# A change to a kernel

A Trainium2 kernel in raw Bass for eight cores. Each change is traced through the code before it is run; then its result is given, and at the end why.

## The inputs

From the reference program:

~~~python
D_MODEL = 1024
BATCH = 1
SEQ = 1024
DEPTH = 1
SSM_EXPAND = 2
SSM_D_INNER = SSM_EXPAND * D_MODEL
SSM_HEAD_DIM = 64
SSM_HEADS = SSM_D_INNER // SSM_HEAD_DIM
SSM_GROUPS = 8
SSM_STATE = 128
SSM_CONV = 4
SSM_CHUNK = 256
SSM_XBC = SSM_D_INNER + 2 * SSM_GROUPS * SSM_STATE
SC_WIDTH = D_MODEL
SC_CONV = 3
D_IN_PROJ = SSM_D_INNER + SSM_XBC + SSM_HEADS + 4 * SC_WIDTH
SPLIT_Z = SSM_D_INNER
SPLIT_XBC = SPLIT_Z + SSM_XBC
SPLIT_DT = SPLIT_XBC + SSM_HEADS
SPLIT_SCB = SPLIT_DT + SC_WIDTH
SPLIT_SCC = SPLIT_SCB + SC_WIDTH
SPLIT_SCX = SPLIT_SCC + SC_WIDTH
N_BRANCH = 2
DN_ALPHA = (2 * DEPTH) ** 0.25
DN_BETA = (8 * DEPTH) ** -0.25
LN_EPS = 1e-5
RMS_EPS = 1e-5
DT_MIN = 1e-3
DT_MAX = 1e-1
kernel_name = "hybrid_ssd_shortconv_gated_merge"
_drawn_inputs = setup_inputs
def setup_inputs(seed: int = 0) -> dict:
    key = jax.random.key(seed)
    ks = jax.random.split(key, 20)
    f32 = jnp.float32
    nrm = lambda k, shape, sc: jax.random.normal(k, shape, f32) * sc
    u_dt = jax.random.uniform(ks[7], (DEPTH, SSM_HEADS), f32)
    dt0 = jnp.exp(u_dt * (math.log(DT_MAX) - math.log(DT_MIN)) + math.log(DT_MIN))
    dt_bias = dt0 + jnp.log(-jnp.expm1(-dt0))
    return {
        "x": nrm(ks[0], (BATCH, SEQ, D_MODEL), 1.0),
        "c": nrm(ks[1], (BATCH, D_MODEL), 1.0),
        "w_mod": nrm(ks[2], (DEPTH, D_MODEL, 3 * D_MODEL), 0.5 * D_MODEL ** -0.5),
        "b_mod": nrm(ks[3], (DEPTH, 3 * D_MODEL), 0.01),
        "w_in": nrm(ks[4], (DEPTH, D_MODEL, D_IN_PROJ), D_MODEL ** -0.5),
        "conv_ssm_w": nrm(ks[5], (DEPTH, SSM_CONV, SSM_XBC), SSM_CONV ** -0.5),
        "conv_ssm_b": nrm(ks[6], (DEPTH, SSM_XBC), 0.01),
        "dt_bias": dt_bias,
        "a_log": jnp.log(jax.random.uniform(ks[8], (DEPTH, SSM_HEADS), f32, 1.0, 16.0)),
        "d_skip": 1.0 + nrm(ks[9], (DEPTH, SSM_HEADS), 0.1),
        "ssm_norm_w": 1.0 + nrm(ks[10], (DEPTH, SSM_D_INNER), 0.1),
        "conv_sc_w": nrm(ks[11], (DEPTH, SC_CONV, SC_WIDTH), SC_CONV ** -0.5),
        "w_branch_a": nrm(ks[12], (DEPTH, SSM_D_INNER, D_MODEL), DN_BETA * SSM_D_INNER ** -0.5),
        "w_branch_b": nrm(ks[13], (DEPTH, SC_WIDTH, D_MODEL), DN_BETA * SC_WIDTH ** -0.5),
        "w_gate": nrm(ks[14], (DEPTH, D_MODEL, N_BRANCH * D_MODEL), D_MODEL ** -0.5),
        "b_gate": nrm(ks[15], (DEPTH, N_BRANCH * D_MODEL), 0.01),
        "w_out": nrm(ks[16], (DEPTH, D_MODEL, D_MODEL), DN_BETA * D_MODEL ** -0.5),
        "ln_g": 1.0 + nrm(ks[17], (DEPTH, D_MODEL), 0.1),
        "ln_b": nrm(ks[18], (DEPTH, D_MODEL), 0.01),
    }
def setup_inputs(seed=0):
    import zlib
    import numpy as np
    out = dict(_drawn_inputs(seed))
    spreads = {}
    factors = {'b_mod': 8.0,
     'conv_ssm_b': 8.0,
     'd_skip': 8.0,
     'ssm_norm_w': 6.386,
     'b_gate': 30.065,
     'ln_b': 5.848}
    for name, (base, spread) in spreads.items():
        noise = np.random.default_rng([zlib.crc32(name.encode()), seed]).standard_normal(out[name].shape)
        drawn = base * np.exp(spread * noise) if base else spread * noise
        out[name] = __import__('jax').numpy.asarray(drawn.astype(out[name].dtype))
    for name, factor in factors.items():
        out[name] = (out[name] * factor).astype(out[name].dtype)
    return out
~~~

## The kernel

This version passes the check below. Parts that the changes do not touch are left out, as marked.

~~~python
import numpy as np
import concourse.bass as bass
from concourse import mybir
F32 = mybir.dt.float32
F32R = mybir.dt.float32r
ALU = mybir.AluOpType
ACT = mybir.ActivationFunctionType
N_CORES = 8
P = 128
SEQ = 1024
D = 1024
KT = D // P
CH = SEQ // P
OWN = SEQ - P
HALF = 512
QUARTER = 256
INNER = 2 * D
GROUPS = 8
GW = INNER // GROUPS
HEADS = 32
HPG = HEADS // GROUPS
HD = INNER // HEADS
HALO = 4
WIN = P + HALO
LN_EPS = 1e-5
RMS_EPS = 1e-5
ALPHA = 2.0 ** 0.25
X_COL = INNER
B_COL = X_COL + INNER
C_COL = B_COL + GROUPS * P
DT_COL = C_COL + GROUPS * P
SCB_COL = DT_COL + HEADS
SCC_COL = SCB_COL + D
SCX_COL = SCC_COL + D
SCG_COL = SCX_COL + D
CONV_W = 0
CONV_B = CONV_W + 4 * 32
SC_W = CONV_B + 32
B_MOD = SC_W + 3 * 8
NORM_W = B_MOD + 16
C_VEC = NORM_W + 16
MASK = C_VEC + 8
N_PAR = MASK + CH
R_DTB, R_ALOG, R_DSKIP, R_GATE = 0, HEADS, 2 * HEADS, 3 * HEADS
R_MOD = R_GATE + 2 * D
R_LNG = R_MOD + D
R_LNB = R_LNG + D
R_C = R_LNB + D
N_ROWS = R_C + D
RAW, RING = 3, 5
TAIL_RAW = 8
TAIL_EARLY = 4
AHEAD = RING - 1
CV = 2
X_BY_SCALAR = 5
MOD_RING = 2
WIN_RING = 3
LO_PARTS = 2
LO_COLS = HALF // LO_PARTS
def schedule():
    own = {
        3: ([("C", 1)], [("SG", 0)]), 4: ([("SCC", 1)], [("SCX", 1)]), 5: ([], [("SB", 0)]),
        6: ([("C", 2)], [("SG", 1)]), 7: ([("SCC", 2), ("WA", 0)], [("WA", 1), ("SCX", 2)]), 8: ([], [("Z", 1)]),
        9: ([("C", 3)], [("SB", 1)]), 10: ([("SCC", 3), ("WA", 2)], [("WA", 3), ("SCX", 3)]), 11: ([], [("GT", 2)]),
        12: ([("C", 4)], []), 13: ([("SCC", 4), ("WA", 4)], [("WA", 5), ("SCX", 4)]), 14: ([], [("Z", 2)]),
        15: ([("C", 5)], []), 16: ([("SCC", 5), ("WA", 6)], [("WA", 7), ("SCX", 5)]), 17: ([], [("GT", 3)]),
        18: ([("C", 6)], [("SCC", 6)]), 19: ([("SCC", 7), ("WA", 8)], [("WA", 9), ("SCX", 6)]), 20: ([], [("Z", 3)]),
        21: ([("WA", 10), ("C", 7)], [("SCX", 7), ("WA", 11)]), 22: ([], [("GT", 1)]),
    }
    gate_mods = {5: (0,), 7: (1,), 8: (2,), 10: (3,), 11: (4,), 13: (5,), 14: (6,), 16: (7,), 17: (8,)}
    between = {16: [("qT", 0)], 19: [("gate", 0)], 22: [("qT", 1)]}
    jobs = [("first", 0), ("lo", ("P", 2, 0)), ("tap", 0), ("tap", 1),
            ("dt", 0), ("conv", 0), ("conv", 1), ("P", 2), ("dtT", 0), ("Q", 2), ("T", 0),
            ("tap", 2), ("C", 0), ("SCC", 0), ("decay", 0), ("hi", ("P", 3, 0)),
            ("conv", 2), ("Z", 0), ("T", 1), ("SCX", 0)]
    for i in range(3, 3 * GROUPS - 1):
        g, r = divmod(i, 3)
        jobs += [("P", i)] + (between.get(i, []) if r else [("A", g - 1)]) + [("Q", i), ("T", i - 1), ("tap", i)]
        jobs += own[i][0] + [("conv", i)] + own[i][1]
        jobs += [("mod", m) for m in gate_mods.get(i, ())] + [(("state", "y", "yT")[r], g - 1)]
        jobs += [("rms", g - 1)] if r == 2 else []
    i, g = 3 * GROUPS - 1, GROUPS - 1
    jobs += [("rms", g - 1), ("P", i), ("yT", g - 1), ("Q", i), ("tap", i), ("hi", ("WA", 2 * g - 1, 0)), ("conv", i),
             ("T", i - 1), ("WA", 2 * g - 2), ("GT", 0), ("T", i), ("WA", 2 * g - 1), ("A", g),
             ("state", g), ("WB", 0), ("y", g), ("WB", 1), ("yT", g), ("rms", g), ("WB", 2), ("WA", 2 * g), ("mix", 0),
             ("WB", 3), ("mT", 0), ("WA", 2 * g + 1), ("mix", 1), ("WO", 0), ("mT", 1), ("WO", 2), ("WO", 1), ("WO", 3)]
    return jobs
WINDOWS = ("C", "SCC", "SCX")
N_UNITS = {"first": 2, "P": 1, "Z": 4, "SG": 4, "SB": 4, "GT": 4,
           "WB": 2, "WA": 1, "WO": 2}
WHOLE = ("WB", "WO")
N_TFILLS = {"dt": 2, "dtT": 1, "decay": 1, "T": 2, "A": 1, "state": 1, "y": 1, "yT": 1, "qT": 1, "mT": 1, "gate": 2}
N_OFILLS = {"C": 1, "SCC": 1, "SCX": 1, "Z": 1, "SG": 1, "SB": 1, "GT": 1, "WB": 1, "WA": 1, "WO": 1}
def numbered():
    unit, tfill, ofill = {}, {}, {}
    n = t = o = 0
    for job in schedule():
        unit[job], tfill[job], ofill[job] = n, t, o
        n += N_UNITS.get(job[0], 0)
        t += N_TFILLS.get(job[0], 0)
        if job[0] in ("WB", "WO") and job[1] % 2:
            ofill[job] = ofill[(job[0], job[1] - 1)]
        else:
            o += N_OFILLS.get(job[0], 0)
    return unit, tfill, ofill, n
def tile_kind(i):
    return divmod(i, 3)
def conv_tile(i):
    g, r = tile_kind(i)
    return 16 + g if r == 0 else 2 * g + r - 1
def build(nc, x, par_in, rows_in, w_mod, w_mod_gate, w_dt, w_units, w_windows, out):
    jobs = schedule()
    unit, tfill, ofill, n_units = numbered()
    vector_units = [unit[(i[0], i[1])] + i[2] for kind, i in jobs if kind == "lo"]
    whole_units = [unit[job] + k for job in jobs if job[0] in WHOLE for k in range(N_UNITS[job[0]])]
    def lo_by_vector(n):
        return n in vector_units
    def slot_before(n):
        return max(m for m in range(n % RING, n, RING) if m not in whole_units)
    def split_count(n):
        return sum(m not in whole_units for m in range(n + 1))
    def lo_value(n):
        return sum(lo_by_vector(m) == lo_by_vector(n) and m not in whole_units for m in range(n + 1))
    top = [1152]
    def place(name, shape, dt=F32, at=None):
        size = (4 * int(np.prod(shape[1:])) + 31) // 32 * 32
        where = top[0] if at is None else at
        if at is None:
            top[0] += size
        return nc.alloc_sbuf_tensor_at(name, shape, dt, offset=where)
    u2 = place("u2", [P, 2, KT, SEQ], F32R)
    u_at = top[0] - 64 * 1024
    w_sc = place("w_sc", [P, 2, KT, D], at=u_at)
    raw = place("raw", [P, RAW, 1024])
    w_hi = place("w_hi", [P, RING, 1024], F32R)
    w_lo = place("w_lo", [P, RING, 1024], F32R)
# ... lines 137 to 144 left out
    xt_at = top[0]
# ... lines 146 to 152 left out
    h_f = place("h_f", [P, KT, P])
# ... lines 154 to 198 left out
    mv = place("mv", [P, CH, 2])
    rstd = place("rstd", [P, CH])
    shift_x = place("shift_x", [P, CH], at=xw_at + 7424)
    sq = place("sq", [P, GROUPS])
    y_rstd = place("y_rstd", [P, GROUPS])
    eps = place("eps", [P, 2])
    std_e = place("std_e", [P, 2])
    stats_e, mv_e, rstd_e = stats[:].rearrange("p a b c -> p (a b) c"), mv[:, 0, :], rstd[:, 0:1]
    assert top[0] <= nc.sbuf_usable_end, (top[0], nc.sbuf_usable_end)
    raw_tail = place("raw_tail", [P, KT, SEQ], at=u_at + 32 * 1024)
    mx = place("mx", [P, D], at=u_at)
    m_f = place("m_f", [P, KT, P], at=u_at + 4096)
    res = place("res", [P, D], at=u_at + 12288)
    ob = place("ob", [P, D], at=u_at + 16384)
    mb = place("mb", [P, D], at=u_at + 24576)
    x_own = place("x_own", [P, D], at=u_at + 8192)
    lng_b = place("lng_b", [P, D], at=u_at + 20480)
    lnb_b = place("lnb_b", [P, D], at=u_at + 28672)
    pair = [nc.alloc_psum_tensor(f"pair{k}", [P, SEQ], F32) for k in range(2)]
    tbs = nc.alloc_psum_tensor("tbs", [P, SEQ], F32)
    tb = [tbs[:, HALF * k:HALF * (k + 1)] for k in range(2)]
    ows = nc.alloc_psum_tensor("ows", [P, SEQ], F32)
    ow = [ows[:, HALF * k:HALF * (k + 1)] for k in range(2)]
    last_columns = tb[tfill[("mT", 0)] % 2][:, 0:QUARTER]
    S = nc.alloc_semaphore
    consts = S("consts")
# ... lines 225 to 232 left out
    used = S("units_multiplied")
    t_filled, t_free = S("t_filled"), [S("t_free0"), S("t_free1")]
# ... lines 235 to 238 left out
    mod_ready, gate_s, b1_s = S("mod_ready"), S("gate_steps"), S("scale_bias_plus_one")
    x_filled, uf_s, um_s, uhi_s = S("x_filled"), S("u_written"), S("u_masked"), S("u_hi")
    ulo_pool, ulo_vec = S("u_lo_by_pool"), S("u_lo_by_vector")
    tap_s, conv_s, silu_s, silu_half_s = S("first_tap"), S("taps_added"), S("tile_ready"), S("last_tile_half_ready")
    dt_sum_s, dts, dta, exp_a_s = S("dt_parts_added"), S("dt_steps"), S("dt_act_steps"), S("exp_a_ready")
    bo_s = S("b_own_copied")
    c_s, c_ready, v_s = S("c_taps"), S("c_ready"), S("v_steps")
    am_s = S("am_ready")
    st_s, m_s, comb_s, sq_s = S("state_copied"), S("m_ready"), S("combine_steps"), S("squared")
    ms_s, y_rstd_s = S("y_mean_square"), S("y_rstd_ready")
    yhi_s = S("y_hi_written")
    tg_s = S("tg_ready")
    bg_in, x_own_in, late_in, last_s = S("gate_block_bias_in"), S("x_own_in"), S("late_in"), S("last_columns")
    mb_s, mx_s, fin_s = S("mix_prepared"), S("mixed"), S("final_steps")
    out_ready, out_s = S("out_weighted"), S("out_stored")
    std_s, root_vec = S("last_root_by_scalar"), S("last_inverse_root")
    GT_ORDER = [i for kind, i in jobs if kind == "GT"]
    win_jobs = [job for job in jobs if job[0] in WINDOWS]
    win_count = win_jobs.index
    tail = unit[("WB", 0)]
    last_branch_bank = pair[0][:, 0:HALF]
    def raw_slot(n):
        m = n - tail
        if m < 0:
            return n % RAW
        turn = m % (RAW + TAIL_RAW)
        if TAIL_EARLY <= turn < TAIL_EARLY + RAW:
            return (tail - RAW + turn - TAIL_EARLY) % RAW
        return RAW + (turn if turn < TAIL_EARLY else turn - RAW)
    def raw_loads(n):
        return sum(raw_slot(m) == raw_slot(n) for m in range(n + 1))
    def raw_unit(n):
        slot = raw_slot(n)
        if slot < RAW:
            return raw[:, slot, :].rearrange("p (j c) -> p j c", j=2)
        h, s = divmod(slot - RAW, TAIL_EARLY)
        return raw_tail[:, 2 * s:2 * s + 2, HALF * h:HALF * (h + 1)]
    def hi_unit(n):
        return w_hi[:, n % RING, :].rearrange("p (j c) -> p j c", j=2)
    def lo_unit(n):
        return w_lo[:, n % RING, :].rearrange("p (j c) -> p j c", j=2)
    def last_unit(job):
        return unit[job] + N_UNITS[job[0]] - 1
    def wait_used(eng, job):
        eng.wait_ge(used, last_unit(job) + 1)
    def wait_window(eng, job):
        eng.wait_ge(win_used, win_count(job) + 1)
    def wait_t(eng, t):
        eng.wait_ge(t_filled, t + 1)
    def wait_t_read(eng, t):
        eng.wait_ge(t_free[t % 2], t // 2 + 1)
    def wait_o_read(eng, o):
        eng.wait_ge(o_free[o % 2], o // 2 + 1)
    def wait_lo(eng, n):
        eng.wait_ge(lo_vec if lo_by_vector(n) else lo_pool, lo_value(n))
    def x_bank(kt):
        return pair[1] if kt == 1 else tbs
    def u_steps(kt, h):
        return 2 * kt + h + 1
    def wait_u_lo(eng, kt):
        eng.wait_ge(ulo_pool, min(kt + 1, KT - 1))
        eng.wait_ge(ulo_vec, kt + 1 if kt < KT - 1 else KT + 1)
    def bg_of(k):
        return bg_last if k == len(GT_ORDER) - 1 else bg_row
    def heads_of(row, g, n=HPG, h0=0):
        return row[:, HPG * g + h0:HPG * g + h0 + n]
    with nc.Block() as block:
        @block.sync
        def _(sp):
            def load_gate_mod(m):
                if m >= MOD_RING:
                    sp.wait_ge(gate_s, m - MOD_RING + 1)
                if m < KT:
                    sp.dma_start(wm[:, m % MOD_RING, :], w_mod_gate[m]).then_inc(mod_in[m % MOD_RING], 16)
                else:
                    sp.dma_start(wm[0:1, m % MOD_RING, :], rows_in[0:1, R_MOD:R_MOD + D]).then_inc(mod_in[m % MOD_RING], 16)
            def load_unit(n):
                if tail <= n < tail + TAIL_EARLY:
                    wait_used(sp, ("P", 3 * GROUPS - 1))
                elif tail + TAIL_EARLY + RAW <= n < tail + RAW + TAIL_RAW:
                    wait_used(sp, ("GT", 0))
                elif n >= RAW:
                    before = n - (RAW + TAIL_RAW if n >= tail + RAW + TAIL_RAW else RAW + TAIL_EARLY if n >= tail else RAW)
                    if before in whole_units:
                        sp.wait_ge(used, before + 1)
                    else:
                        wait_lo(sp, before)
                sp.dma_start(raw_unit(n), w_units[n].rearrange("p (j c) -> p j c", j=2)).then_inc(raw_in[raw_slot(n)], 16)
            def load_x(first, end):
                for c in range(first, end):
                    sp.dma_start(xt[:, c, :], x[P * c:P * (c + 1), :]).then_inc(x_in[c], 16)
            def load_mod(kt):
                for a in range(2):
                    sp.dma_start(w_sc[:, a, kt, :], w_mod[kt, a]).then_inc(sc_in[kt][a], 16)
# ... lines 333 to 344 left out
            def load_window(job):
                k = win_count(job)
                if k >= WIN_RING:
                    sp.wait_ge(win_used, k - WIN_RING + 1)
                sp.dma_start(w_win[:, k % WIN_RING, :], w_windows[k]).then_inc(win_in[k % WIN_RING], 16)
            gt_loaded = [0]
            def load_gate_bias():
                k = gt_loaded[0]
                gt_loaded[0] += 1
                if k == len(GT_ORDER) - 1:
                    sp.wait_ge(gate_s, KT + 1)
                elif k:
                    wait_o_read(sp, ofill[("GT", GT_ORDER[k - 1])])
                sp.dma_start(bg_of(k)[:],
                             rows_in[0:1, R_GATE + HALF * GT_ORDER[k]:R_GATE + HALF * (GT_ORDER[k] + 1)]
                             .partition_broadcast(P).rearrange("p a d -> p (a d)")).then_inc(bg_in, 16)
# ... lines 361 to 389 left out
        def _(act):
            a_ = nc.scalar
            split = [0]
            def split_hi(upto):
                while split[0] <= min(upto, n_units - 1):
                    n = split[0]
                    split[0] += 1
                    if n in whole_units:
                        continue
                    act.wait_ge(raw_in[raw_slot(n)], 16 * raw_loads(n))
                    if n >= RING:
                        act.wait_ge(used, slot_before(n) + 1)
                    a_.copy(hi_unit(n), raw_unit(n)).then_inc(hi_done, 1)
            def normalise(c):
                act.wait_ge(rstd_s, c // (CH // 2) + 1)
                a_.activation(xt[:, c, :], xt[:, c, :], ACT.Identity, bias=shift_x[:, c:c + 1],
                              scale=rstd[:, c:c + 1]).then_inc(xn_act, 1)
# ... lines 407 to 433 left out
            for job in jobs:
                kind, i = job
                t, o = tfill[job], ofill[job]
                decays_follow = kind == "P" and i >= 3 and tile_kind(i)[1] == 0
# ... lines 438 to 448 left out
                elif kind == "tap":
# ... lines 450 to 453 left out
                    if i >= CV:
                        wait_t(act, tfill[("T", i - CV)] + 1)
                        if tile_kind(i - CV)[1] == 0:
                            act.wait_ge(bo_s, tile_kind(i - CV)[0] + 1)
# ... lines 458 to 464 left out
                elif kind == "conv":
                    act.wait_ge(conv_s, 3 * (i + 1))
                    if i < 3 * GROUPS - 1:
                        a_.activation(cv[:, i % CV, :], cv[:, i % CV, :], ACT.Silu).then_inc(silu_s, 1)
                    else:
                        for h in range(2):
# ... lines 471 to 473 left out
                elif kind == "dtT":
                    act.wait_ge(dts, 1)
                    a_.activation(dtv[2][:], dtv[1][:], ACT.Exp, scale=-1.0).then_inc(dta, 1)
                    act.wait_ge(dts, 2)
                    a_.activation(dtv[4][:], dtv[3][:], ACT.Ln).then_inc(dta, 1)
                elif kind == "decay":
                    wait_t(act, t)
                    a_.activation(wdec[:, 0:CH - 1, :].rearrange("p c h -> p (c h)"), tb[t % 2][:, 0:HEADS * (CH - 1)],
                                  ACT.Exp).then_inc(dta, 1)
                    a_.activation(dec_in[:], tb[t % 2][:, 256:256 + HEADS], ACT.Exp).then_inc(t_free[t % 2], 1)
                elif kind == "T" and tile_kind(i)[1] == 0:
                    g = tile_kind(i)[0]
                    act.wait_ge(silu_s, i + 1)
                    if g:
                        wait_t(act, tfill[("state", g - 1)])
                    a_.copy(b_own[:], cv[:, i % CV, OWN:SEQ]).then_inc(bo_s, 1)
                    for k in range(2):
                        n_c = (4, 3)[k]
                        wait_t(act, t + k)
                        a_.copy(bt[:, 4 * k:4 * k + n_c, :],
                                tb[(t + k) % 2][:, 0:P * n_c].rearrange("p (c n) -> p c n", c=n_c)
                                ).then_inc(t_free[(t + k) % 2], 1)
                elif kind == "C":
                    wait_o_read(act, o)
                    a_.activation(c_own[:, i % 2, :], c_own[:, i % 2, :], ACT.Silu).then_inc(c_ready, 1)
                elif kind == "SCC":
                    wait_window(act, job)
                    if i >= 2:
                        act.wait_ge(v_s, 3 * (i - 2) + 1)
                    a_.copy(scc[:, i % 2, :], ow[o % 2][:, 0:WIN]).then_inc(o_free[o % 2], 1)
                elif kind in ("Z", "SG"):
                    dst = (sz if kind == "Z" else q)[:, HALF * i:HALF * (i + 1)]
                    wait_used(act, job)
                    a_.activation(dst, ow[o % 2][:], ACT.Silu).then_inc(o_free[o % 2], 1)
                elif kind == "GT":
                    wait_o_read(act, o)
                    a_.activation(tg[:, HALF * i:HALF * (i + 1)], tz[:], ACT.Tanh, scale=0.5).then_inc(tg_s, 1)
                elif kind == "A":
                    if i:
                        wait_t(act, tfill[("y", i - 1)])
                    wait_t(act, t)
                    a_.activation(e_s[:].rearrange("p h l -> p (h l)"), tb[t % 2][:], ACT.Exp
                                  ).then_inc(t_free[t % 2], 1)
                    split_hi(unit[job] - 1 + AHEAD)
                elif kind == "gate":
                    for b in range(2):
                        wait_t(act, t + b)
                        a_.copy(acc_g[:, HALF * b:HALF * (b + 1)], tb[(t + b) % 2][:]).then_inc(t_free[(t + b) % 2], 1)
                elif kind == "yT":
                    wait_t(act, t)
                    if i:
                        wait_used(act, ("WA", 2 * i - 1))
                    for j in range(2):
                        a_.activation(y_hi[:, j, :], tb[t % 2][:, P * j:P * (j + 1)], ACT.Copy,
                                      scale=par[:, NORM_W + 2 * i + j:NORM_W + 2 * i + j + 1]).then_inc(yhi_s, 1)
                elif kind == "rms":
                    act.wait_ge(comb_s, 4 * (i + 1))
                    if i:
                        act.wait_ge(sq_s, i)
                    a_.activation(yt[:], y_g[:, i % 2, :], ACT.Square, accum_out=sq[:, i:i + 1]).then_inc(sq_s, 1)
                elif kind == "mT":
                    wait_t(act, t)
                    a_.copy(m_f[:, 4 * i:4 * i + 4, :], tb[t % 2][:].rearrange("p (c n) -> p c n", c=4)
                            ).then_inc(t_free[t % 2], 1)
            act.wait_ge(consts, 7)
            a_.activation(std_e[:, 0:1], eps[:, 0:1], ACT.Sqrt, bias=eps[:, 0:1], scale=1.0).then_inc(std_s, 1)
            act.wait_ge(fin_s, 11)
            a_.activation(std_e[:, 1:2], mv_e[:, 1:2], ACT.Sqrt, bias=eps[:, 0:1], scale=1.0).then_inc(std_s, 1)
        @block.gpsimd
        def _(pool):
            g_ = nc.gpsimd
            g_.memset(mhalf[:], -0.5).then_inc(consts, 1)
            g_.memset(ones[:], 1.0).then_inc(consts, 1)
            pool.wait_ge(consts, 2)
            g_.affine_select(out=ident[:], in_=ones[:], compare_op=ALU.is_equal, fill=0.0, base=0,
                             pattern=[[-1, P]], channel_multiplier=1).then_inc(consts, 1)
# ... lines 550 to 556 left out
            def split_lo(n):
                pool.wait_ge(hi_done, split_count(n))
                for j in range(2):
                    for h in range(LO_PARTS):
                        cs = slice(LO_COLS * h, LO_COLS * (h + 1))
                        last = g_.tensor_tensor(lo_unit(n)[:, j, cs], raw_unit(n)[:, j, cs], hi_unit(n)[:, j, cs],
                                                ALU.subtract)
                last.then_inc(lo_pool, 1)
            roots = [0]
            def inverse_root(out, var, scale, eps, root, done):
                roots[0] += 1
                g_.tensor_scalar(ms[:, 0:root], var, scale, eps, ALU.mult, ALU.add).then_inc(var_s, 1)
                pool.wait_ge(var_s, roots[0])
                g_.tensor_tensor(out, ms[:, 0:root], mhalf[:, 0:root], ALU.pow).then_inc(done, 1)
            def x_rstd(half):
                cs = slice(CH // 2 * half, CH // 2 * (half + 1))
                pool.wait_ge(ln_s, 3 * CH // 2 * (half + 1))
                inverse_root(rstd[:, cs], mv[:, cs, 1], 1.0, LN_EPS, CH // 2, root_s)
            def y_root(g):
                pool.wait_ge(sq_s, g + 1)
                inverse_root(y_rstd[:, g:g + 1], sq[:, g:g + 1], 1.0 / GW, RMS_EPS, 1, y_rstd_s)
# ... lines 578 to 583 left out
            def u_mask(kt):
                for h in range(2):
                    ends = uf[:, kt % 2, HALF * h:HALF * (h + 1)].rearrange("p (c n) -> p c n", c=4)[:, :, P - HALO:P]
                    mask = par[:, MASK + 4 * h:MASK + 4 * h + 4].unsqueeze(2).broadcast_to([P, 4, HALO])
                    pool.wait_ge(uf_s, u_steps(kt, h))
                    g_.tensor_tensor(ends, ends, mask, ALU.mult).then_inc(um_s, 1)
            def u_lo(kt):
                pool.wait_ge(uhi_s, u_steps(kt, 0))
                for part in range(LO_PARTS):
                    cs = slice(LO_COLS * part, LO_COLS * (part + 1))
                    last = g_.tensor_tensor(u2[:, 1, kt, cs], uf[:, kt % 2, cs], u2[:, 0, kt, cs], ALU.subtract)
                last.then_inc(ulo_pool, 1)
# ... lines 596 to 601 left out
            pool.wait_ge(wdt_hi_s, 1)
            g_.tensor_tensor(wdt[:, :, HEADS:2 * HEADS], wdt_raw[:], wdt[:, :, 0:HEADS], ALU.subtract).then_inc(wdt_lo_s, 1)
            am_at = {unit[("P", min(3 * g + 3, 3 * GROUPS - 1))]: g for g in range(GROUPS)}
            root_at = {unit[("WA", 2 * g)]: g for g in range(GROUPS - 2)}
            root_at[unit[("GT", 0)] + 2] = GROUPS - 2
            root_at[last_unit(("WB", 3))] = GROUPS - 1
            for n in range(2, n_units):
# ... lines 609 to 612 left out
                if n in am_at:
                    g = am_at[n]
                    pool.wait_ge(dts, 13)
                    wait_t(pool, tfill[("decay", 0)])
                    if g:
                        wait_t(pool, tfill[("A", g - 1)])
                    for am, a_own in ((am_hi, a_hi), (am_lo, a_lo)):
                        g_.tensor_tensor(am[:], tri[:].unsqueeze(1).broadcast_to([P, HPG, P]),
# ... lines 621 to 623 left out
        def _(dve):
            v = nc.vector
            def x_rstd(half):
                cs = slice(CH // 2 * half, CH // 2 * (half + 1))
                dve.wait_ge(root_s, half + 1)
                v.scalar_tensor_tensor(out=shift_x[:, cs], in0=mv[:, cs, 0], scalar=-1.0, in1=rstd[:, cs],
                                       op0=ALU.mult, op1=ALU.mult).then_inc(rstd_s, 1)
            def x_stats(c):
                dve.wait_ge(x_in[c], 16)
                if c >= 2:
                    dve.wait_ge(ln_s, 3 * (c - 1))
                for k in range(2):
                    v.bn_stats(stats[:, c % 2, k, :], xt[:, c, HALF * k:HALF * (k + 1)]).then_inc(ln_s, 1)
                dve.wait_ge(ln_s, 3 * c + 2)
                v.bn_aggr(mv[:, c, :], stats[:, c % 2, :, :].rearrange("p a b -> p (a b)")).then_inc(ln_s, 1)
            def add_mod(kt):
                if kt == 0:
                    dve.wait_ge(c_bank_s, 1)
                    dve.wait_ge(b1_s, 1)
                for a, start, total in ((0, par[:, B_MOD + kt:B_MOD + kt + 1], shift), (1, b_scale1[:, kt:kt + 1], scale1)):
                    dve.wait_ge(sc_in[kt][a], 16)
                    v.tensor_tensor_reduce(out=w_sc[:, a, kt, :], in0=w_sc[:, a, kt, :], in1=ows[:], scale=1.0, scalar=start,
                                           op0=ALU.mult, op1=ALU.add, accum_out=total[:, kt:kt + 1]).then_inc(mod_ready, 1)
            def add_gate_mod(m):
                dve.wait_ge(mod_in[m % MOD_RING], 16 * (m // MOD_RING + 1))
                rows = wm[:, m % MOD_RING, :]
                if m:
                    dve.wait_ge(gate_s, m)
                if m == 0:
                    v.tensor_scalar(acc_g[:], rows, par[:, C_VEC:C_VEC + 1], None, ALU.mult).then_inc(gate_s, 1)
                elif m < KT:
                    v.scalar_tensor_tensor(out=acc_g[:], in0=rows, scalar=par[:, C_VEC + m:C_VEC + m + 1], in1=acc_g[:],
                                           op0=ALU.mult, op1=ALU.add).then_inc(gate_s, 1)
                else:
                    v.tensor_tensor(acc_g[0:1, :], acc_g[0:1, :], rows[0:1, :], ALU.add).then_inc(gate_s, 1)
            def split_lo(n):
                dve.wait_ge(hi_done, split_count(n))
                v.tensor_tensor(lo_unit(n), raw_unit(n), hi_unit(n), ALU.subtract).then_inc(lo_vec, 1)
# ... lines 662 to 673 left out
            def u_lo(kt, h):
                hs = slice(HALF * h, HALF * (h + 1))
                dve.wait_ge(uhi_s, u_steps(kt, h))
                v.tensor_tensor(u2[:, 1, kt, hs], uf[:, kt % 2, hs], u2[:, 0, kt, hs], ALU.subtract).then_inc(ulo_vec, 1)
# ... lines 678 to 685 left out
                def done(ins):
                    step[0] += 1
                    ins.then_inc(dts, 1)
# ... lines 689 to 725 left out
            for job in jobs:
# ... lines 727 to 806 left out
                elif kind == "state":
                    wait_t(dve, t)
                    if i:
                        wait_t(dve, tfill[("y", i - 1)])
                    v.tensor_copy(st[:], tb[t % 2][:, 0:GW]).then_inc(st_s, 1)
                    if i:
                        dve.wait_ge(m_s, i)
                    v.tensor_tensor(cbm[:], tb[t % 2][:, GW:GW + P], tri[:], ALU.mult).then_inc(t_free[t % 2], 1)
                    wait_t_read(dve, t)
                    wait_t_read(dve, tfill[("A", i)])
                    v.tensor_tensor(e_s[:], e_s[:], cbm[:].unsqueeze(1).broadcast_to([P, HPG, P]), ALU.mult
                                    ).then_inc(m_s, 1)
                elif kind == "y":
                    bank = tb[t % 2]
                    wait_t(dve, t)
                    if i >= 2:
                        wait_t(dve, tfill[("yT", i - 2)])
                    if i:
                        dve.wait_ge(sq_s, i)
# ... lines 826 to 831 left out
                    dve.wait_ge(comb_s, 4 * i + 2)
                    v.tensor_tensor(yt[:], yt[:], bank[:, GW:2 * GW], ALU.add).then_inc(t_free[t % 2], 1)
                    wait_t_read(dve, t)
                    wait_o_read(dve, ofill[("Z", i // 2)])
                    v.tensor_tensor(y_g[:, i % 2, :], yt[:], sz[:, GW * i:GW * (i + 1)], ALU.mult).then_inc(comb_s, 2)
                elif kind == "yT":
                    wait_t(dve, t)
                    dve.wait_ge(yhi_s, 2 * i + 2)
                    for j in range(2):
                        ins = v.scalar_tensor_tensor(out=y_lo[:, j, :], in0=tb[t % 2][:, P * j:P * (j + 1)],
                                                     scalar=par[:, NORM_W + 2 * i + j:NORM_W + 2 * i + j + 1],
                                                     in1=y_hi[:, j, :], op0=ALU.mult, op1=ALU.subtract)
                    ins.then_inc(t_free[t % 2], 1)
                elif kind == "WA":
                    g, b = divmod(i, 2)
# ... lines 847 to 869 left out
                elif kind == "WB":
# ... lines 871 to 878 left out
                    else:
                        wait_used(dve, job)
                        v.scalar_tensor_tensor(out=mb[:, h], in0=tg[:, D + HALF * b:D + HALF * (b + 1)], scalar=1.0,
                                               in1=ow[o % 2][:], op0=ALU.add, op1=ALU.mult).then_inc(o_free[o % 2], 1)
                        wait_o_read(dve, o)
                        dve.wait_ge(mb_s, 4 * b + 2)
                        v.tensor_tensor(mb[:, h], mb[:, h], ya[:, h], ALU.add).then_inc(mb_s, 2)
                elif kind == "qT":
                    wait_t(dve, t)
                    wait_o_read(dve, ofill[("SCX", 4 * i + 3)])
                    v.tensor_tensor(h_f[:, 4 * i:4 * i + 4, :].rearrange("p c n -> p (c n)"), tb[t % 2][:],
                                    v_sc[:, 4 * i:4 * i + 4, :].rearrange("p c n -> p (c n)"), ALU.mult
                                    ).then_inc(t_free[t % 2], 1)
                elif kind == "WO" and i % 2:
                    b = i // 2
                    dve.wait_ge(x_own_in, 16)
                    wait_t_read(dve, tfill[("gate", 0)] + b)
                    for first, groups, before in ([(0, 2, 0)] if b == 0 else [(2, 1, 4), (3, 1, 7)]):
                        h = slice(QUARTER * first, QUARTER * (first + groups))
                        dve.wait_ge(last_s, max(first, 1))
                        v.scalar_tensor_tensor(out=res[:, h], in0=last_columns if first == 3 else ows[:, h], scalar=0.5, in1=acc_g[:, h],
                                               op0=ALU.mult, op1=ALU.mult).then_inc(fin_s, 1)
                        dve.wait_ge(fin_s, before + 1)
                        v.scalar_tensor_tensor(out=res[:, h], in0=x_own[:, h], scalar=ALPHA, in1=res[:, h], op0=ALU.mult,
                                               op1=ALU.add).then_inc(fin_s, 1)
                        dve.wait_ge(fin_s, before + 2)
                        for k in range(first, first + groups):
                            v.bn_stats(stats_e[:, k, :], res[:, QUARTER * k:QUARTER * (k + 1)]).then_inc(fin_s, 1)
            dve.wait_ge(fin_s, 10)
            v.bn_aggr(mv_e, stats_e.rearrange("p a b -> p (a b)")).then_inc(fin_s, 1)
            dve.wait_ge(fin_s, 11)
            dve.wait_ge(late_in, 32)
            for b in range(2):
                h = slice(HALF * b, HALF * (b + 1))
                v.scalar_tensor_tensor(out=res[:, h], in0=res[:, h], scalar=mv_e[:, 0:1], in1=lng_b[:, h],
                                       op0=ALU.subtract, op1=ALU.mult).then_inc(out_ready, 1)
                if b == 0:
                    dve.wait_ge(std_s, 2)
# ... lines 917 to 924 left out
        def _(pe):
            mm = nc.tensor.matmul
            tr = nc.tensor.transpose
            def three(bank, s_hi, s_lo, m_hi, m_lo, start, stop):
                mm(bank, s_hi, m_hi, start=start, stop=False)
                mm(bank, s_hi, m_lo, start=False, stop=False)
                return mm(bank, s_lo, m_hi, start=False, stop=stop)
            def tile_part(n, i, h, ks):
                s, hs = n % RING, slice(HALF * h, HALF * (h + 1))
                for k in ks:
                    f = slice(P * k, P * (k + 1))
                    last = three(pair[i % 2][:, hs], w_hi[:, s, f], w_lo[:, s, f], u2[:, 0, k, hs], u2[:, 1, k, hs],
                                 k == 0, k == KT - 1)
                return last
            def unit_block(bank, n, j, hi, lo):
                wait_lo(pe, n)
                for k in (2 * j, 2 * j + 1):
                    s, cs = n % RING, slice(HALF * (k % 2), HALF * (k % 2 + 1))
                    last = three(bank[:], hi[:, k, :], lo[:, k, :], w_hi[:, s, cs], w_lo[:, s, cs], k == 0, k == KT - 1)
                last.then_inc(used, 1)
            def whole_block(bank, n, j, rows):
                pe.wait_ge(raw_in[raw_slot(n)], 16 * raw_loads(n))
                for k in (2 * j, 2 * j + 1):
                    last = mm(bank[:], rows[:, k, :], raw_unit(n)[:, k % 2, :], start=k == 0, stop=k == KT - 1)
                last.then_inc(used, 1)
            def t_bank(t):
                if t >= 2:
                    wait_t_read(pe, t - 2)
                return tb[t % 2]
            def o_bank(o):
                if o >= 2:
                    wait_o_read(pe, o - 2)
                return ow[o % 2]
            def x_transposes(kt):
                for c in range(CH):
                    if kt >= 2 and c % 4 == 0:
                        pe.wait_ge(uf_s, u_steps(kt - 1 if kt > 2 else 0, c // 4))
                    if kt == 0 and c % 4 == 0:
                        pe.wait_ge(xn_act, X_BY_SCALAR if c else CH // 2)
                    if kt == 0 and X_BY_SCALAR <= c < CH - 1:
                        pe.wait_ge(xn_vec, c - X_BY_SCALAR + 1)
                    if kt == 0 and c == CH - 1:
                        pe.wait_ge(xn_pool, 1)
                    last = tr(x_bank(kt)[:, P * c:P * (c + 1)], xt[:, c, P * kt:P * (kt + 1)], ident[:])
                last.then_inc(x_filled, 1)
            def first_hi(n, k, lo_of_weights):
                f = slice(P * k, P * (k + 1))
                w = (w_lo if lo_of_weights else w_hi)[:, n % RING, f]
                for h in range(2):
                    hs = slice(HALF * h, HALF * (h + 1))
                    pe.wait_ge(uhi_s, u_steps(k, h))
                    mm(pair[n][:, hs], w, u2[:, 0, k, hs], start=k == 0 and not lo_of_weights, stop=False)
            def first_lo(n, k):
                f = slice(P * k, P * (k + 1))
                for h in range(2):
                    hs = slice(HALF * h, HALF * (h + 1))
                    last = mm(pair[n][:, hs], w_hi[:, n % RING, f], u2[:, 1, k, hs], start=False, stop=k == KT - 1)
                if k == KT - 1:
                    last.then_inc(used, 1)
# ... lines 984 to 1009 left out
            for job in jobs:
# ... lines 1011 to 1024 left out
                elif kind == "Q":
                    tile_part(unit[("P", i)], i, 1, range(KT)).then_inc(used, 1)
                elif kind == "dtT":
                    bank = t_bank(t)
                    for k in range(2):
                        wait_t_read(pe, tfill[("dt", 0)] + k)
                    for c in range(CH):
                        last = tr(bank[:, 2 * HEADS * c:2 * HEADS * (c + 1)], dt_raw[:, P * c:P * (c + 1)],
                                  ident[0:2 * HEADS, 0:2 * HEADS])
                    last.then_inc(t_filled, 1)
                elif kind == "decay":
# ... lines 1036 to 1038 left out
                    for d in range(1, CH - 1):
                        mm(bank[:, 0:HEADS * (CH - 1 - d)], ones[:], a_t[:, d:CH - 1, :], start=False, stop=d == CH - 2)
                    mm(bank[:, 256:256 + HEADS], tri[:], a_t[:, CH - 1, :], start=True, stop=True).then_inc(t_filled, 1)
                elif kind == "T":
                    for h in range(2):
# ... lines 1044 to 1053 left out
                    bank, w = o_bank(o), win_count(job)
                    pe.wait_ge(win_in[w % WIN_RING], 16 * (w // WIN_RING + 1))
                    if w == 0:
                        pe.wait_ge(uwin_s, KT)
                    for k in range(KT):
                        last = mm(bank[:, 0:WIN], w_win[:, w % WIN_RING, P * k:P * (k + 1)], u_win[:, k, :],
                                  start=k == 0, stop=k == KT - 1)
                    last.then_inc(win_used, 1)
                elif kind in ("Z", "SG", "SB", "GT"):
                    bank = o_bank(o)
                    for j in range(4):
                        unit_block(bank, n + j, j, u2[:, 0, :, OWN:SEQ], u2[:, 1, :, OWN:SEQ])
                elif kind == "WO" and i:
                    bank = ow[o % 2] if i % 2 else o_bank(o)
                    wait_t_read(pe, tfill[("mT", i % 2)])
                    for j in range(2):
                        pe.wait_ge(raw_in[raw_slot(n + j)], 16 * raw_loads(n + j))
                    def columns(cs, n0, ks, dst=None):
                        for k in ks:
                            last = mm(bank[:, cs] if dst is None else dst, m_f[:, k, :], raw_unit(n0 + (k % 4) // 2)[:, k % 2, cs], start=k == 0,
                                      stop=k == KT - 1)
                        return last
                    low, high, half = slice(0, QUARTER), slice(QUARTER, HALF), KT // 2
                    if i == 1:
                        columns(slice(0, HALF), n, range(half, KT)).then_inc(last_s, 1)
                    elif i == 2:
                        columns(low, n, range(half))
                    else:
                        columns(low, n, range(half, KT)).then_inc(last_s, 1)
                        columns(high, unit[("WO", 2)], range(half), last_columns)
                        columns(high, n, range(half, KT), last_columns).then_inc(last_s, 1)
                elif kind in ("WB", "WO"):
                    bank = ow[o % 2] if i % 2 else o_bank(o)
                    for j in range(2):
                        if kind == "WB":
                            wait_t_read(pe, tfill[("qT", i % 2)])
                        else:
                            wait_t_read(pe, tfill[("mT", i % 2)])
                        whole_block(bank, n + j, 2 * (i % 2) + j, h_f if kind == "WB" else m_f)
                elif kind == "A":
                    bank = t_bank(t)
                    pe.wait_ge(am_s, 2 * i + 2)
                    mm(bank[:], strict_r[:], am_hi[:].rearrange("p h l -> p (h l)"), start=True, stop=False)
                    mm(bank[:], strict_r[:], am_lo[:].rearrange("p h l -> p (h l)"), start=False, stop=True
                       ).then_inc(t_filled, 1)
                elif kind == "state":
                    bank = t_bank(t)
                    for r in range(3):
                        for k in range(2):
                            wait_t_read(pe, tfill[("T", 3 * i + r)] + k)
                    pe.wait_ge(bo_s, i + 1)
                    pe.wait_ge(c_ready, i + 1)
                    for c in range(CH - 1):
                        mm(bank[:, 0:GW], bt[:, c, :], xw[:, c, :], start=c == 0, stop=c == CH - 2)
                    mm(bank[:, GW:GW + P], b_own[:], c_own[:, i % 2, :], start=True, stop=True).then_inc(t_filled, 1)
                elif kind == "y":
                    bank = t_bank(t)
# ... lines 1111 to 1123 left out
                elif kind == "WA":
                    g = i // 2
                    bank, s = last_branch_bank if i == 2 * GROUPS - 1 else o_bank(o), n % RING
                    wait_t_read(pe, tfill[("yT", g)])
                    wait_lo(pe, n)
                    for j in range(2):
                        cs = slice(HALF * j, HALF * (j + 1))
                        last = three(bank[:], y_hi[:, j, :], y_lo[:, j, :], w_hi[:, s, cs], w_lo[:, s, cs],
                                     j == 0, j == 1)
                    last.then_inc(used, 1)
                elif kind == "qT":
                    bank = t_bank(t)
# ... lines 1136 to 1151 left out
    def stationary(w):
        return [w.reshape(KT, P, P).transpose(1, 0, 2).reshape(P, KT * P)]
    def moving(w):
        return [w[2 * P * j:2 * P * (j + 1)].reshape(2, P, HALF).transpose(1, 0, 2).reshape(P, 2 * HALF)
                for j in range(w.shape[0] // (2 * P))]
    def prefix(i):
        g, r = tile_kind(i)
        c0 = B_COL + P * g if r == 0 else X_COL + GW * g + P * (r - 1)
        return stationary(w_in[:, c0:c0 + P])
    units, windows = [], []
    for kind, i in schedule():
# ... lines 1163 to 1166 left out
        elif kind in WINDOWS:
            c0 = {"C": C_COL, "SCC": SCC_COL, "SCX": SCX_COL}[kind] + P * i
            windows += stationary(w_in[:, c0:c0 + P])
        elif kind in ("Z", "SG", "SB"):
# ... lines 1171 to 1182 left out
def kernel(**inputs):
# ... lines 1184 to 1187 left out
    columns = lambda row: row.reshape(-1, P).T
# ... lines 1189 to 1202 left out
    for core in range(N_CORES):
# ... lines 1204 to 1211 left out
    given = {name: nc.dram_tensor(name, value.shape, F32, kind="ExternalInput").ap() for name, value in in_maps[0].items()}
    out = nc.dram_tensor("out", (P, D), F32, kind="ExternalOutput").ap()
# ... lines 1214 to 1218 left out
~~~

## The check

Each version is built for the chip and then run in the instruction-level simulator with its race detector on. The run must end, and the outputs must be finite and agree with the reference within bounds. A version can fail by a data race, a semaphore race, a deadlock, NaN or inf, wrong values, a read of memory that it has not written, or a refusal by the build. The simulator fills memory that was never written with NaN and refuses most reads of bytes that still belong to an earlier tile.

## Change 1, to the kernel above

~~~diff
--- before.py
+++ after.py
@@ -88,7 +88,7 @@
 WINDOWS = ("C", "SCC", "SCX")
 N_UNITS = {"first": 2, "P": 1, "Z": 4, "SG": 4, "SB": 4, "GT": 4,
            "WB": 2, "WA": 1, "WO": 2}
-WHOLE = ("WB", "WO")
+WHOLE = (("WB", 0), ("WB", 1), ("WB", 2), ("WB", 3), ("WO", 2), ("WO", 3))
 N_TFILLS = {"dt": 2, "dtT": 1, "decay": 1, "T": 2, "A": 1, "state": 1, "y": 1, "yT": 1, "qT": 1, "mT": 1, "gate": 2}
 N_OFILLS = {"C": 1, "SCC": 1, "SCX": 1, "Z": 1, "SG": 1, "SB": 1, "GT": 1, "WB": 1, "WA": 1, "WO": 1}
 def numbered():
@@ -112,7 +112,7 @@
     jobs = schedule()
     unit, tfill, ofill, n_units = numbered()
     vector_units = [unit[(i[0], i[1])] + i[2] for kind, i in jobs if kind == "lo"]
-    whole_units = [unit[job] + k for job in jobs if job[0] in WHOLE for k in range(N_UNITS[job[0]])]
+    whole_units = [unit[job] + k for job in jobs if job in WHOLE for k in range(N_UNITS[job[0]])]
     def lo_by_vector(n):
         return n in vector_units
     def slot_before(n):
@@ -208,8 +208,10 @@
     raw_tail = place("raw_tail", [P, KT, SEQ], at=u_at + 32 * 1024)
     mx = place("mx", [P, D], at=u_at)
     m_f = place("m_f", [P, KT, P], at=u_at + 4096)
-    res = place("res", [P, D], at=u_at + 12288)
-    ob = place("ob", [P, D], at=u_at + 16384)
+    m_hi = place("m_hi", [P, KT, P], F32R, at=u_at + 12288)
+    m_lo = place("m_lo", [P, KT, P], F32R, at=u_at + 16384)
+    res = place("res", [P, D], at=xt_at)
+    ob = place("ob", [P, D], at=xt_at + 4096)
     mb = place("mb", [P, D], at=u_at + 24576)
     x_own = place("x_own", [P, D], at=u_at + 8192)
     lng_b = place("lng_b", [P, D], at=u_at + 20480)
@@ -248,6 +250,7 @@
     ms_s, y_rstd_s = S("y_mean_square"), S("y_rstd_ready")
     yhi_s = S("y_hi_written")
     tg_s = S("tg_ready")
+    m_hi_s, m_f_s = S("m_hi_written"), S("m_copied")
     bg_in, x_own_in, late_in, last_s = S("gate_block_bias_in"), S("x_own_in"), S("late_in"), S("last_columns")
     mb_s, mx_s, fin_s = S("mix_prepared"), S("mixed"), S("final_steps")
     out_ready, out_s = S("out_weighted"), S("out_stored")
@@ -533,8 +536,9 @@
                     a_.activation(yt[:], y_g[:, i % 2, :], ACT.Square, accum_out=sq[:, i:i + 1]).then_inc(sq_s, 1)
                 elif kind == "mT":
                     wait_t(act, t)
-                    a_.copy(m_f[:, 4 * i:4 * i + 4, :], tb[t % 2][:].rearrange("p (c n) -> p c n", c=4)
-                            ).then_inc(t_free[t % 2], 1)
+                    four = slice(4 * i, 4 * i + 4)
+                    a_.copy(m_hi[:, four, :], tb[t % 2][:].rearrange("p (c n) -> p c n", c=4)).then_inc(m_hi_s, 1)
+                    a_.copy(m_f[:, four, :], tb[t % 2][:].rearrange("p (c n) -> p c n", c=4)).then_inc(m_f_s, 1)
             act.wait_ge(consts, 7)
             a_.activation(std_e[:, 0:1], eps[:, 0:1], ACT.Sqrt, bias=eps[:, 0:1], scale=1.0).then_inc(std_s, 1)
             act.wait_ge(fin_s, 11)
@@ -889,6 +893,12 @@
                     v.tensor_tensor(h_f[:, 4 * i:4 * i + 4, :].rearrange("p c n -> p (c n)"), tb[t % 2][:],
                                     v_sc[:, 4 * i:4 * i + 4, :].rearrange("p c n -> p (c n)"), ALU.mult
                                     ).then_inc(t_free[t % 2], 1)
+                elif kind == "mT":
+                    wait_t(dve, t)
+                    dve.wait_ge(m_hi_s, i + 1)
+                    four = slice(4 * i, 4 * i + 4)
+                    v.tensor_tensor(m_lo[:, four, :], tb[t % 2][:].rearrange("p (c n) -> p c n", c=4), m_hi[:, four, :],
+                                    ALU.subtract).then_inc(t_free[t % 2], 1)
                 elif kind == "WO" and i % 2:
                     b = i // 2
                     dve.wait_ge(x_own_in, 16)
@@ -1063,9 +1073,22 @@
                     bank = o_bank(o)
                     for j in range(4):
                         unit_block(bank, n + j, j, u2[:, 0, :, OWN:SEQ], u2[:, 1, :, OWN:SEQ])
-                elif kind == "WO" and i:
+                elif kind == "WO" and i < 2:
+                    bank = ow[o % 2] if i else o_bank(o)
+                    pe.wait_ge(m_hi_s, i + 1)
+                    wait_t_read(pe, tfill[("mT", i)])
+                    for j in range(2):
+                        wait_lo(pe, n + j)
+                        for k in (4 * i + 2 * j, 4 * i + 2 * j + 1):
+                            s, cs = (n + j) % RING, slice(HALF * (k % 2), HALF * (k % 2 + 1))
+                            last = three(bank[:], m_hi[:, k, :], m_lo[:, k, :], w_hi[:, s, cs], w_lo[:, s, cs], k == 0, k == KT - 1)
+                        if i == 0:
+                            last.then_inc(used, 1)
+                    if i:
+                        last.then_inc(last_s, 1)
+                elif kind == "WO":
                     bank = ow[o % 2] if i % 2 else o_bank(o)
-                    wait_t_read(pe, tfill[("mT", i % 2)])
+                    pe.wait_ge(m_f_s, i % 2 + 1)
                     for j in range(2):
                         pe.wait_ge(raw_in[raw_slot(n + j)], 16 * raw_loads(n + j))
                     def columns(cs, n0, ks, dst=None):
@@ -1074,22 +1097,17 @@
                                       stop=k == KT - 1)
                         return last
                     low, high, half = slice(0, QUARTER), slice(QUARTER, HALF), KT // 2
-                    if i == 1:
-                        columns(slice(0, HALF), n, range(half, KT)).then_inc(last_s, 1)
-                    elif i == 2:
+                    if i == 2:
                         columns(low, n, range(half))
                     else:
                         columns(low, n, range(half, KT)).then_inc(last_s, 1)
                         columns(high, unit[("WO", 2)], range(half), last_columns)
                         columns(high, n, range(half, KT), last_columns).then_inc(last_s, 1)
-                elif kind in ("WB", "WO"):
+                elif kind == "WB":
                     bank = ow[o % 2] if i % 2 else o_bank(o)
                     for j in range(2):
-                        if kind == "WB":
-                            wait_t_read(pe, tfill[("qT", i % 2)])
-                        else:
-                            wait_t_read(pe, tfill[("mT", i % 2)])
-                        whole_block(bank, n + j, 2 * (i % 2) + j, h_f if kind == "WB" else m_f)
+                        wait_t_read(pe, tfill[("qT", i % 2)])
+                        whole_block(bank, n + j, 2 * (i % 2) + j, h_f)
                 elif kind == "A":
                     bank = t_bank(t)
                     pe.wait_ge(am_s, 2 * i + 2)
~~~

### Trace

1. The hunks in diff order:
 - `WHOLE` becomes a tuple of jobs. ("WO", 0) and ("WO", 1) leave it.
 - `whole_units` tests `job in WHOLE`.
 - `m_hi` and `m_lo` (F32R, 4096 bytes each) go at u_at+12288 and u_at+16384. `res` and `ob` move to xt_at and xt_at+4096.
 - Semaphores `m_hi_s` and `m_f_s` are added.
 - ACT "mT" makes two copies, to `m_hi` and `m_f`, and no longer increments `t_free`.
 - DVE gains "mT", which writes `m_lo` and increments `t_free`.
 - PE "WO" with i < 2 uses hi/lo products. i of 2 and 3 wait on `m_f_s`.
 - PE drops the i == 1 branch of `columns` and the WO arm of "WB".

2. Unit numbers. With T = `tail`, the closing jobs give WB0 T, T+1; WB1 T+2, T+3; WB2 T+4, T+5; WA14 T+6; WB3 T+7, T+8; WA15 T+9; WO0 T+10, T+11; WO2 T+12, T+13; WO1 T+14, T+15; WO3 T+16, T+17. The newly split units are T+10, T+11, T+14 and T+15. `N_UNITS`, `unit` and `ofill` do not depend on `WHOLE`, so the numbering stands.

3. Are ring slots of `w_hi` reused too early? `slot_before(n)` skips whole units.
 - T+10: T+5 and T are whole, so it is T-5, and the wait is used >= T-4.
 - T+11: T+6, used >= T+7 (WA14 finished).
 - T+14: T+9, used >= T+10 (WA15 finished).
 - T+15: T+10, used >= T+11.
 The last needs an increment from the first WO0 unit, and `if i == 0: last.then_inc(used, 1)` supplies it for j=0 and again for j=1. WO2, WO1 and WO3 increment nothing, and nobody waits above T+11. The Trainium skill's tensor engine page says matmuls complete in program order, so the count is a valid position.

4. Is the low half ordered too? Pool's `split_lo` waits `hi_done >= split_count(n)`, and `split_count` uses the same `whole_units`. `w_lo` for T+15 is therefore written after ACT saw used >= T+11, when the matmuls of T+10 are complete. PE calls `wait_lo(pe, n + j)`, and `lo_value` also counts from `whole_units`. The pool lines that skip whole units (609 to 612) are left out.

5. Can raw slots be overwritten before the new split reads them? For m = 10, `raw_slot` is 3 + 7 = 10. For m = 11 turn is 0, slot 3, whose previous owner is T (whole). For m = 14 and 15 the slots are 6 and a raw slot, whose owners are T+3 and T+4 (both whole). m = 17 replaces T+6 and waits on `wait_lo`, as before. The next owner of any newly split slot would be T+21 or later, past T+17. This closes.

6. Deadlock? `split_hi` runs AHEAD = 4 in front, but most of its call sites are in left-out lines. At WO0, the job before mT1, unit[job] is T+10 and upto would be T+15. ACT would then wait for used >= T+11 before its own mT1 copies. WO0 on PE precedes mT1 and needs `m_hi_s` 1, `t_free` for mT0, and the lows of T+10 and T+11. ACT and DVE reach those at mT0, and the highs of T+10 and T+11 need only WA14 finished. No job in that chain waits for mT1. Pool passes `root_at[last_unit(("WB", 3))]` at T+8, which needs `sq_s` 8 from rms 7, earlier on ACT. No cycle appears.

7. DVE order: mix0, WB3, mT0, WA15, mix1, mT1, then the WO1 work. mT0 waits for PE's mT0 fill and `m_hi_s >= 1`. ACT reaches that after the same fill, without waiting for DVE's WA15. mT1 waits for PE's mT1, which follows WO0, and that needs only DVE's mT0. This closes as well.

8. `t_free` counts. Each mT fill still gives exactly one increment, now from DVE. The two fills have consecutive t and so opposite banks. The preceding fill of each bank had to be read before `t_bank` let PE refill it, so increments from different engines stay ordered.

9. PE operands for WO0: `pe.wait_ge(m_hi_s, 1)` covers `m_hi` blocks 0 to 3, and `wait_t_read` covers `m_lo`. For i=0, k is 0,1 then 2,3. For i=1, k is 4,5 then 6,7, with `m_hi_s >= 2` and the mT1 read. start is at k=0 and stop at k=7. WO2 between them uses the other bank, because `ofill` of WO1 equals that of WO0 and WO2 has the next number. WO1 leaves an inc of `last_s` to 1; WO3 gives 2 and 3. DVE waits 1, 2 and 3, so the counts agree.

10. WO2 reads `m_f` blocks 0 to 3 after `m_f_s >= 1`. WO3 reads blocks 4 to 7, and 0 to 3 for the high columns, after `m_f_s >= 2`. WO3 writes `last_columns` in the bank of mT0. ACT's later read of that bank finished with `m_f_s` 1, and DVE's with the `t_free` that WO0 waited for. Although `t_free` no longer implies that ACT is done, no write passes through that gap.

11. Do ACT and DVE meet in one PSUM bank? ACT increments `m_hi_s` after `m_hi` and then runs the `m_f` copy from `tb[t % 2]`. DVE starts on `m_hi_s` and reads the same bank. Nothing orders those two reads. The Trainium skill's PSUM page says that on silicon even ScalarE read against VectorE read in one bank and quadrant raises a collision. In yT, by contrast, DVE waits for both ACT reads (`yhi_s, 2 * i + 2`). Both accesses are reads of unchanging bytes, so no value can depend on their order in a byte-based race check. Whether the check counts a read pair as a bank conflict is not settled by the code. This stays open as a real exposure.

12. Memory. `m_hi` and `m_lo` end at u_at+20480, where `lng_b` begins. `mx`, `m_f` and `x_own` end at 12288. `raw_tail` begins at 32768. The old contents there are `u2` blocks, last read by PE in GT0, before the mT fill on which ACT waits. DVE writes `m_lo` after the same fill.

13. `res` and `ob` at xt_at take 8192 bytes. The owners of those bytes are partly left out (146 to 152). DVE writes `res` only after `last_s` 1, when every convolution, state and branch matmul has completed on PE. A buffer used by those is dead and transitively ordered. A buffer live until the end would clash, but none is visible there.

14. Operand legality. ACT writes F32R from fp32 PSUM as `y_hi` does. DVE takes one PSUM input and one SBUF input, as in `y_lo`. All matmuls of the WO0/WO1 group pair F32R with F32R, and those of WO2/WO3 pair F32 with F32. Dropping lo × lo matches the accuracy of the other split products.

15. Weighing. Counts, ring reuse, groups and the moved `t_free` all hold. The riskiest new access is the pair of unordered reads of the mT bank. As to values, it is closed by both being reads and by WO3's `m_f_s` wait before the bank is rewritten. The aliasing at xt_at is the second uncertainty. The forecast is a pass, with the bank conflict as the likeliest failure.

Verdict before the run: it passes the check (chance of passing: 64 in 100).

### Result

The version failed with a data race.

~~~text
PsumBankConflict: PSUM bank conflict (core 0): DVE READ(tbs) and the earlier Activation READ(tbs) both use PSUM bank 4, partitions 0-31, and nothing orders them: the earlier instruction is Activation instruction #278 and engine DVE is only synchronized with Activation instructions through #277.
Prior Instruction I-1155 : ACT TensorCopy out=[dt.float32@m_f_127_set:[[1024, 128], [1, 512]]] in=[dt.float32@tbs_set:[[1024, 128], [1, 512]]]  update:S[m_copied]++1
Current Instruction I-2627 : DVE TensorTensor wait:S[m_hi_written]>=1 out=[dt.float32r@m_lo_129_set:[[1024, 128], [1, 512]]] in=[dt.float32@tbs_set:[[1024, 128], [1, 512]], dt.float32r@m_hi_128_set:[[1024, 128], [1, 512]]] op=AluOpType.subtract  update:S[t_free0]++1
~~~

## Trying a fix

Step 11 found this. Activation #278 is the `m_f` copy from `tbs`; `S[m_hi_written]>=1` covers only #277, the `m_hi` copy, so DVE's subtract reads bank 4 unordered. DVE must also wait for `m_f_s`, as its `yT` does for both ACT reads.

~~~diff
--- before.py
+++ after.py
@@ -897,4 +897,5 @@
                     wait_t(dve, t)
                     dve.wait_ge(m_hi_s, i + 1)
+                    dve.wait_ge(m_f_s, i + 1)
                     four = slice(4 * i, 4 * i + 4)
                     v.tensor_tensor(m_lo[:, four, :], tb[t % 2][:].rearrange("p (c n) -> p c n", c=4), m_hi[:, four, :],
~~~

ACT adds one to `m_f_s` at each mT, so `i + 1` names the second copy of the same fill in both mT jobs, and DVE's `t_free` increment now follows both ACT reads. ACT issues that copy directly after `m_hi` and waits for nothing between, so no cycle arises. No space changes. What remains is a hidden fault: `res` and `ob` over the left-out owners at `xt_at`, or the left-out split call sites. Chance of passing: 83 in 100.

The patched version passed the check.

The pass confirms the cause and cures it; the patched version was not run on a chip. The patch gives up the overlap of DVE's subtract with ACT's `m_f` copy, so PE's ("WO", 0) and ("WO", 1) products also start only after that copy. "DVE must also wait for `m_f_s`" names one cure of several: ACT's second copy could instead wait for DVE's read. The doubts about the owners at `xt_at` and the split call sites rested on left-out lines.

## Why change 1 failed

The deciding rule is in the message and in the Trainium skill's PSUM page: two engines on one bank and quadrant must be ordered, reads against reads included. Before the change DVE had no "mT" branch: ACT alone read the filled bank, once, and its own `t_free` increment told PE when the bank could be filled again.

A chip would be exposed too. The page records `PSUM_COLLISION`, status 1004 and mostly wrong data for colliding ScalarE and VectorE reads. Whether these two reads overlap in time was not run.

The trace in hindsight. Step 11 stated the deciding rule and left the pair as "a real exposure"; step 15 set it aside as "closed by both being reads". Step 15 still named the bank conflict as the likeliest failure, but its forecast of a pass leaned on a check by bytes, while step 11 had called it unsettled whether a read pair counts. The contrast with `dve.wait_ge(yhi_s, 2 * i + 2)` was already in step 11 and should have decided it.

Step 8 counted one `t_free` increment per fill correctly, but that increment no longer covered ACT's second read. In the patched version it does. Step 10 is right that no write passes through that gap; the conflict is between the two reads of step 11.

Step 5 holds. For T+11 turn is 0, which gives slot 3 by `RAW + turn`. T+15 has turn 4, slot `(tail - RAW) % RAW`, and its previous user is T+4, as stated.

To carry over. When a change makes a second engine read a PSUM bank, check that each of its accesses is ordered, before or after, against every access that the other engine makes to the same bank and quadrant, even if both only read. A wait that counts only the first of two accesses leaves the second unordered.
